# A change to a kernel

A Trainium2 kernel in raw Bass. Each change is traced through the code before it is run; then its result is given, and at the end why.

## The inputs

From the reference program:

~~~python
D_MODEL = 1024
BATCH = 1
SEQ = 256
DEPTH = 1
NSA_HEADS = 8
NSA_KV_GROUPS = 2
NSA_GROUP = NSA_HEADS // NSA_KV_GROUPS
NSA_HEAD_DIM = 64
ROPE_DIM = NSA_HEAD_DIM // 4
ROPE_THETA = 500000.0
CMP_BLOCK = 32
CMP_STRIDE = 16
CMP_HIDDEN = 256
SLC_BLOCK = 64
SLC_TOPK = 16
WINDOW = 512
Q_BLOCK = 128
RET_HEADS = 4
RET_QK_DIM = 128
RET_V_DIM = 256
RET_CHUNK = 128
RET_ROPE_THETA = 10000.0
D_FF = 2816
CONV_WIDTH = 3
EPS = 1e-6
NEG = -1e30
NSA_Q_W = NSA_HEADS * NSA_HEAD_DIM
NSA_KV_W = NSA_KV_GROUPS * NSA_HEAD_DIM
RET_QK_W = RET_HEADS * RET_QK_DIM
RET_V_W = RET_HEADS * RET_V_DIM
IN_SPLITS = (NSA_Q_W, 6 * NSA_KV_W, 3 * NSA_HEADS, RET_QK_W, RET_QK_W, RET_V_W, RET_V_W, 2 * D_MODEL)
IN_PROJ_W = sum(IN_SPLITS)
DEPTH_2 = 2
N_HEADS_A = 8
D_COMP_A = 32
D_V_A = 2 * D_COMP_A
WIDTH_A = N_HEADS_A * D_V_A
ROPE_DIMS = D_COMP_A // 4
WIDTH_B = 512
CONV_WIDTH_2 = 31
N_GROUPS_C = 4
GROUP_C = 128
WIDTH_C = N_GROUPS_C * GROUP_C
N_BRANCH = 3
def setup_inputs(seed=0):
    out = dict(first_inputs(seed))
    for name, value in second_inputs(seed + 1).items():
        if name != "x":
            out[name + "_2"] = value
    return out
def setup_inputs(seed=0):
    import zlib
    import numpy as np
    out = dict(_drawn_inputs(seed))
    spreads = {}
    factors = {'cmp_pe_k': 8.0,
     'cmp_pe_v': 8.0,
     'ret_gn_w': 6.322,
     'norm_ffn_w': 2.777,
     'ffn_conv_b': 4.691,
     'qnorm_g_2': 5.899,
     'knorm_g_2': 6.627,
     'lambda_q1_2': 8.0,
     'lambda_q2_2': 5.48,
     'subln_g_2': 6.386,
     'conv_b_2': 3.434,
     'conv_ln_g_2': 5.611,
     'conv_ln_b_2': 6.351,
     'b_gate_2': 8.0,
     'norm2_g_2': 3.185}
    for name, (base, spread) in spreads.items():
        noise = np.random.default_rng([zlib.crc32(name.encode()), seed]).standard_normal(out[name].shape)
        drawn = base * np.exp(spread * noise) if base else spread * noise
        out[name] = jnp.asarray(drawn.astype(out[name].dtype))
    for name, factor in factors.items():
        out[name] = (out[name] * factor).astype(out[name].dtype)
    return out
~~~

## The kernel

This version passes the check below. Parts that the changes do not touch are left out, as marked.

~~~python
import math
from contextlib import ExitStack
import numpy as np
import concourse.bass as bass
from concourse import mybir
F32 = mybir.dt.float32
R32 = mybir.dt.float32r
BF16 = mybir.dt.bfloat16
ALU = mybir.AluOpType
ACT = mybir.ActivationFunctionType
AXX = mybir.AxisListType.X
D = 1024
# ... lines 13 to 16 left out
NFT = FF // 128
CW = 2048
NRAW, NHI, AHEAD = 6, 4, 3
def cols(*spans):
    return [c for a, n in spans for c in range(a, a + n)]
def chunk_plan():
# ... lines 23 to 63 left out
        for f in range(NFT):
            wide(f"up{l + 1}_{f}", "w_ffn_in_2", l, cols((128 * f, 128), (FF + 128 * f, 128)), 8, 8)
        wide(f"dn{l + 1}", "w_ffn_out_2", l, cols((0, 1024)), NFT, 2)
    return plan, units
GATES = (8, 9, 10, 11, 0, 1, 2, 3, 4, 5, 6, 7)
SMALL = [
    ("ident", 128), ("mhalf", 16), ("gain0", 8), ("ropen", 64), ("ones", 128), ("madd", 32), ("m01", 32), ("bm", 8),
    ("w2k", 128), ("w2v", 128), ("pe", 32), ("fconv", 4 * 2 * NFT),
    ("gcol", 24), ("lam", 256), ("qkg", 128), ("subg", 128), ("cw", 248), ("cvec", 24), ("bg", 48), ("rope4", 32),
]
NEARLY = 216
SOFF, _n = {}, 0
for _name, _w in SMALL:
    SOFF[_name] = (_n, _w)
    _n += _w
# ... lines 79 to 85 stand in the diff
)
class Rehearsal:
    def call(self, *args, **named):
# ... lines 89 to 95 left out
    def wait_ge(self, sem, value):
        if self.passed.get(sem, 0) < value:
            self.passed[sem] = value
            self.op.wait_ge(SEM.get(sem), value)
SEM = {}
class Count:
    def __init__(self, known):
        self.known, self.value, self.now = known, {}, dict.fromkeys(SEMAPHORES, 0)
    def at(self, sem, *names, by=1):
        self.now[sem] += by
        self.name(sem, *names)
        return SEM.get(sem), by
# ... lines 108 to 111 left out
    def on(self, *name):
        return ("d_out", 0) if self.known is None else self.known[name]
# ... lines 114 to 123 left out
        before, self.holds[b], self.of[name] = self.holds[b], name, b
# ... lines 125 to 132 left out
def run(g):
    for _ in g:
        pass
# ... lines 136 to 139 left out
    for _ in range(n):
# ... lines 141 to 147 left out
def half(n):
    return slice(n * 512, n * 512 + 512)
def tok(tt):
    return slice(tt * 128, tt * 128 + 128)
# ... lines 152 to 155 left out
def rows_steps(u):
    c0, c1 = UNITS[u]
    yield "take", c0, 0, 0, 0
    for k in range(4):
        for tt in range(2):
            yield "mul", c0, k, k, tt
        yield "step", c0, 0, 0, 0
    yield "take", c1, 0, 0, 0
    for tt in range(2):
        for k in range(4):
            yield "mul", c1, k, 4 + k, tt
            if k == 3:
                yield "out", c1, 0, 0, tt
            if k % 2:
                yield "step", c1, 0, 0, 0
def held_steps(u, late):
    c = UNITS[u]
    yield "split", c[1], 0, 0, 0
    for n in range(16):
        tt, kg = n // 8, n % 8
        yield "at", n, 0, 0, 0
        if n == late:
            yield "split", c[0] + AHEAD, 0, 0, 0
        yield "mul", c[kg // 4], kg % 4, kg, tt
        if n == 11 and late:
            yield "split", c[1] + AHEAD, 0, 0, 0
        if kg == 7:
            yield "out", c[1], 0, 0, tt
PLAN, UNITS = chunk_plan()
# ... lines 185 to 191 left out
def place(nc, ctx):
    t = Tiles()
    base = 16640
    def at(name, kb, shape, dt=F32):
        n = int(np.prod(shape[1:])) * (2 if dt == BF16 else 4)
        assert base + int(kb * 1024) + n <= 229344, name
        return nc.alloc_sbuf_tensor_at(name, shape, dt, offset=base + int(kb * 1024))
    t.raw = [at(f"raw{i}", 8 * i, [128, CW]) for i in range(NRAW)]
    t.wlo = [at(f"wlo{i}", 8 * i, [128, CW], R32) for i in range(NRAW)]
    t.whi = [at(f"whi{i}", 48 + 8 * i, [128, CW], R32) for i in range(NHI)]
    t.x = at("x", 80, [128, 2, D])
    t.hh = at("hh", 88, [128, 8, 2, S], R32)
    t.hhi, t.hlo = t.hh[:, :, 0, :], t.hh[:, :, 1, :]
    t.gain = at("gain", 104, [128, D])
# ... lines 206 to 212 left out
    t.xn = [at(f"xn{i}", p + 74 + 4 * i, [128, D]) for i in range(2)]
    t.oah = at("oah", p, [128, 4, S], R32)
    t.oal = at("oal", p + 4, [128, 4, S], R32)
    n0 = p + 8
    t.qkv = [at(f"qkv{i}", n0 + 5.25 * i, [128, 1304]) for i in range(2)]
    t.qT = at("qT", n0 + 10.5, [128, 4, S])
    t.kT = at("kT", n0 + 30.5, [128, 2, 2, S])
# ... lines 220 to 225 stand in the diff
    t.Swl = at("Swl", n0 + 21, [128, 36, 32], R32)
    t.Hs = at("Hs", n0 + 28.5, [32, 512])
    t.Hg = at("Hg", n0 + 35, [128, 2, 2, 32])
# ... lines 229 to 243 left out
    t.zero = at("zero", r0 + 16, [128, 128], BF16)
# ... lines 245 to 262 left out
    t.rs = at("rs", p + 64, [128, S])
# ... lines 264 to 292 left out
    t.psum = ctx.enter_context(nc.psum_tensor("ps", [128, 8, 512], F32))
    t.ps = [t.psum[:, i, :] for i in range(8)]
    t.pb, t.sc, t.tp, t.ob = t.ps[0:4], t.ps[4:6], t.ps[6], t.ps[7]
    return t
def small(t, name):
    a, n = SOFF[name]
    return t.sm[:, a:a + n]
def weights(i, tile):
    kk = PLAN[i][4]
    return tile[:, 0:width(i)].rearrange("p (k n) -> p k n", k=kk)
# ... lines 303 to 305 left out
def sp_program(sp, t, ev, d):
    at, on = ev.at, ev.on
# ... lines 308 to 310 left out
    def load(sem, dst, src, *names):
        sp.op.dma_start(dst, src).then_inc(*at(sem, *names, by=16))
    def load_raw(i):
        if i >= NRAW:
            sp.wait_ge(*on("used", i - NRAW))
# ... lines 316 to 321 left out
    def row(i):
        return d["in_rows"][i:i + 1, :].to_broadcast([128, D])
    def stack_k(l):
        for tt in range(2):
            sp.wait_ge(*on("free", ("k", l, "T", tt)))
        sp.wait_ge(*on("k rest zero", l))
        for j in range(4):
            for r, src in enumerate((t.kh, t.kh, t.kl)):
                load("d_k", t.kst[32 * r:32 * r + 32, j, :, :].bitcast(F32), src[32 * j:32 * j + 32, :, :].bitcast(F32),
                     *([("k stack", l)] * (j + r == 5)))
    def stack_q(l):
        for tt in range(2):
            sp.wait_ge(*on("free", ("q", l, "T", tt)))
        for j in range(4):
            for r, src in enumerate((t.qh, t.ql, t.qh)):
# ... lines 337 to 343 stand in the diff
            load("d_x1", t.x[:, 1, :], d["in_x"][128:256, :], ("x", "in", 1, 0), ("x", "in", 1, 1))
        if i == 4:
            load("d_gain", t.gain[:, :], row(NORMS["n3"][1]), ("gain", "n3"))
        if i == 3:
            load("d_small2", t.sm[:, NEARLY:NSMALL], d["in_small"][:, NEARLY:NSMALL], ("small2",))
        if i == UNITS["up1_0"][0]:
            sp.wait_ge(*on("xn", "n3", 1, 1))
# ... lines 351 to 355 left out
        if i == 30:
            sp.wait_ge(*on("nsa ends", "pe"))
            sp.wait_ge(*on("nsa ends", "dve"))
# ... lines 359 to 362 left out
        for l in range(2):
            if i == UNITS[f"xf{l}"][0]:
                sp.wait_ge(*on("q ends", l, "pe"))
# ... lines 366 to 372 left out
    for tt, h in ((0, 0), (0, 1), (1, 0)):
# ... lines 374 to 380 left out
def pe_program(pe, t, ev, pb):
    at, on = ev.at, ev.on
    ident = small(t, "ident")
    w2 = [small(t, n).rearrange("p (h d) -> p h d", h=2) for n in ("w2k", "w2v")]
    def take_bank(name):
        b, before = pb.take(name)
        if before:
            pe.wait_ge(*on("free", before))
        return b
    def signalled(ins, names, sem="pe_weights"):
        if names:
            ins.then_inc(*at(sem, *names))
# ... lines 393 to 395 left out
        signalled(pe.op.matmul(o, sl, mh, start=False, stop=stop, skip_group_check=True), names)
    def product(o, a, b, start=True, stop=True, names=()):
        signalled(pe.op.matmul(o, a, b, start=start, stop=stop, skip_group_check=True), names, "pe_small")
    def fixed_bank(name, b):
        before = pb.fix(name, b)
        if before:
            pe.wait_ge(*on("free", before))
        return b
    def turned(name, after, src, n, b=None):
        b = take_bank(name) if b is None else fixed_bank(name, b)
        for w in after:
            pe.wait_ge(*on(*w))
# ... lines 408 to 420 stand in the diff
                    b[tt] = take_bank((u, tt))
                n = len(PLAN[i][2])
                wh, wl = weights(i, t.whi[i % NHI]), weights(i, t.wlo[i % NRAW])
                ends = [("got", u, tt)] if kg == 7 else []
                if tt == 1 and k == 3:
                    ends.append(("used", i))
                mul3(t.pb[b[tt]][:, 0:n], hi[:, kg, tok(tt)], lo[:, kg, tok(tt)], wh[:, k, :], wl[:, k, :],
                     kg == 0, kg == 7, ends)
            elif what == "step":
                yield
    def feats(u, hi, lo, nk, data=None):
        i = UNITS[u][0]
        wh, wl = weights(i, t.whi[i % NHI]), weights(i, t.wlo[i % NRAW])
        pe.wait_ge(*on("lo", i))
        pairs = len(PLAN[i][2]) // 256
        for p in range(pairs):
            for k in range(nk):
# ... lines 438 to 442 left out
                for f in range(2):
                    o = t.pb[b][:, f * S:f * S + S]
                    c = p * 256 + f * 128
                    first, last = k == 0 and f == 0, k == nk - 1
                    pe.op.matmul(o, wh[:, k, c:c + 128], hi[:, k, :], start=first, stop=False, skip_group_check=True)
                    pe.op.matmul(o, wh[:, k, c:c + 128], lo[:, k, :], start=False, stop=False, skip_group_check=True)
                    ins = pe.op.matmul(o, wl[:, k, c:c + 128], hi[:, k, :], start=False, stop=last,
                                       skip_group_check=True)
                if last:
                    ins.then_inc(*at("pe_weights", ("got", u, p), *([("used", i)] if p == pairs - 1 else [])))
                yield
    def wide_feats(u, b, data):
        i = UNITS[u][0]
        wh, wl = weights(i, t.whi[i % NHI]), weights(i, t.wlo[i % NRAW])
        pe.wait_ge(*on("lo", i))
        for f in range(2):
            fixed_bank((u, f), b + f)
        for k0 in range(0, 8, 2):
# ... lines 461 to 466 left out
            for k, o, c in pairs:
                ins = pe.op.matmul(o[:, 0:S], wl[:, k, c], t.hhi[:, k, :], start=False, stop=k == 7,
                                   skip_group_check=True)
            if k0 == 6:
                ins.then_inc(*at("pe_weights", ("got", u, 0), ("used", i)))
            yield
    def norm_turned(norm, tt, halves=(0, 1)):
        for h in halves:
            turned(("xT", norm, tt, h), [("xn", norm, tt, h)], t.xn[tt][:, half(h)], 4,
                   None if norm == "n0" else 4 + 2 * tt + h)
    def heads_turned(name, src, nblk, after, banks=None):
        for tt in range(2):
            for g in range(nblk // 4):
                turned((name, tt, g), [after(tt)], src[tt][:, half(g)], 4, banks and banks[tt])
    def x_turned(norm, tt, h):
        for k, n, b in late_groups(tt, h):
            turned(("xT", norm, tt, k), [("x", NORMS[norm][0], tt, h)], t.x[:, tt, k * 128:(k + n) * 128], n, b)
    def late_row(norm):
        for tt in range(2):
            pe.wait_ge(*on("rs wide", norm, tt))
        b = fixed_bank(("rsT", norm), 5)
        for tt in range(2):
            ins = pe.op.transpose(t.ps[b][:, tok(tt)], t.xn[tt][:, 0:128], ident)
# ... lines 490 to 502 stand in the diff
    x2 = t.tp[:, :].rearrange("p (v g s) -> p v g s", v=2, g=2)
    for tt in range(2):
        pe.wait_ge(*on("free", ("kv1", tt)))
# ... lines 506 to 516 left out
    for tt in range(2):
# ... lines 518 to 521 left out
    for kv, u in enumerate(("cmpk", "cmpv")):
        for w in (("Sw split",), ("Swl ident",)):
            pe.wait_ge(*on(*w))
        for c, i in enumerate(UNITS[u]):
            wh, wl = weights(i, t.whi[i % NHI]), weights(i, t.wlo[i % NRAW])
            pe.wait_ge(*on("lo", i))
            for j in range(8):
                jj = slice((kv * 16 + c * 8 + j) * 32, (kv * 16 + c * 8 + j) * 32 + 128)
                sh, sl = (s_[:, :, :].rearrange("p j c -> p (j c)")[:, jj] for s_ in (t.Swh, t.Swl))
                ends = [("used", i)] if j == 7 else []
# ... lines 532 to 536 left out
    for tt in range(2):
# ... lines 538 to 553 left out
        for hf in range(2):
# ... lines 555 to 558 left out
    for hf in range(2):
# ... lines 560 to 582 left out
        tt, hd = units[u]
# ... lines 584 to 605 left out
        tt, hd = units[u]
# ... lines 607 to 618 left out
        for tt in range(2):
# ... lines 620 to 675 left out
    def part_of(us, hi, lo, data):
        chunks = UNITS[us[0]] + UNITS[us[1]]
        banks = {}
        def part(n, ks, tt):
# ... lines 680 to 682 left out
            for k in ks:
                kg = n % 2 * 4 + k
# ... lines 685 to 688 left out
                ends = [("got", *group)] if kg == 7 else []
# ... lines 690 to 699 left out
        for tt in range(2):
# ... lines 701 to 709 left out
    def ffn(n, norm, after):
# ... lines 711 to 722 left out
        def down(i, k, kg, tt, hf, ends=()):
# ... lines 724 to 728 left out
            ends = list(ends) + ([("got", f"dn{n}", tt, hf)] if kg == NFT - 1 else [])
# ... lines 730 to 735 left out
        held = 3 if after else 2
# ... lines 737 to 750 left out
        for tt in range(2):
# ... lines 752 to 755 left out
    def layer(l, norm):
# ... lines 757 to 770 left out
        for n, tt in ((1, 1), (2, 1), (3, 0), (3, 1)):
# ... lines 772 to 781 left out
        def fourier():
            for g in range(5):
# ... lines 784 to 791 left out
                if g >= 1:
# ... lines 793 to 796 left out
                    o, T = (t.ob, t.tp)[k % 2], t.T12[k % 2]
# ... lines 798 to 802 left out
        def attention():
            yield
            for u in range(20):
# ... lines 806 to 827 left out
                if u < 16:
# ... lines 829 to 831 left out
                    pe.wait_ge(*on("q rest zero", l))
# ... lines 833 to 837 left out
        def after_attention():
# ... lines 839 to 851 left out
            for tt in range(2):
                pe.wait_ge(*on("cv rs", l, tt))
# ... lines 854 to 860 left out
        pb.give_back(3)
        for f in range(2):
            run(feats(f"pa{l}_{f}", t.ath, t.atl, 4, lambda k: [("free", (("at", l), tt, 0)) for tt in range(2)]))
        for f in range(2):
            run(feats(f"pb{l}_{f}", t.cvh, t.cvl, 4, lambda k: [("cv split", l)]))
        to_x(f"out{l}", 1, f"n{4 + 2 * l}")
# ... lines 867 to 873 stand in the diff
        return t.ps[pb.find(name)]
    upto = [0]
    def first_splits(i, *ks):
# ... lines 877 to 883 stand in the diff
            i = upto[0]
            upto[0] += 1
            act.wait_ge(*on("raw", i))
            if i >= NHI:
                act.wait_ge(*on("used", i - NHI))
            n = width(i)
            act.op.activation(t.whi[i % NHI][:, 0:n], t.raw[i % NRAW][:, 0:n], ACT.Copy).then_inc(
                *at("act_hi", ("hi", i)))
    def rows(u, out=None):
        for what, i, _, _, tt in rows_steps(u):
            if what == "take":
                splits(i + AHEAD)
            elif what == "out" and out:
                out(tt)
            elif what == "step":
                yield
    def held(u, late, out=None, hooks=None):
        for what, i, _, _, tt in held_steps(u, late):
            if what == "split":
                splits(i)
            elif what == "at" and i in (hooks or {}):
                hooks[i]()
            elif what == "out" and out:
                out(tt)
# ... lines 908 to 915 left out
    def copied(name, dst, src, got=None, scale=1.0):
        act.wait_ge(*on(*(got or name)))
        act.op.activation(dst, src, ACT.Copy, scale=scale).then_inc(*at("act_out", ("free", name)))
    def copied_rows(u, dst, scale=1.0, after=()):
        def out(tt):
            for w in after:
                act.wait_ge(*on(*w))
            n = dst(tt).shape[-1]
            copied((u, tt), dst(tt), bank((u, tt))[:, 0:n], ("got", u, tt), scale)
        return out
    def turned_out(name, dst):
        copied(name, dst, bank(name)[:, :].rearrange("p (k s) -> p k s", k=4))
    def upper(name, dst, src, *after):
        for w in after:
            act.wait_ge(*on(*w))
        act.op.activation(dst, src, ACT.Copy).then_inc(*at("act_small", name))
    def norm_squares(norm, tt, after=(), halves=(0, 1)):
# ... lines 933 to 940 left out
    def pair_squares(tt):
        act.wait_ge(*ev.mine("act_small"))
        for h in range(2):
            act.wait_ge(*on("x", "dn0", tt, h))
            act.op.activation(t.dump[:, 2 * h, :], t.x[:, tt, half(h)], ACT.Square, scale=1.0 / 32,
                              accum_out=st[:, 2 * tt + h:2 * tt + h + 1]).then_inc(*at("act_small"))
            act.wait_ge(*on("gained", tt, h))
# ... lines 948 to 967 stand in the diff
        for first, n, _ in late_groups(tt, h):
            name = ("xT", norm, tt, first)
            act.wait_ge(*on(*name))
            for j in range(n):
                k = first + j
                act.op.activation(t.hhi[:, k, tok(tt)], bank(name)[:, j * 128:j * 128 + 128], ACT.Copy,
                                  scale=gains[:, k:k + 1]).then_inc(*at("act_small", ("h hi", norm, tt, k)))
    def late_row(norm):
        name = ("rsT", norm)
        act.wait_ge(*on(*name))
        act.op.activation(t.rs[:, :], bank(name)[:, 0:S], ACT.Copy).then_inc(
            *at("act_out", ("rs row", norm), ("free", name)))
    def heads_upper(name, nblk, dst):
        for tt in range(2):
# ... lines 982 to 994 stand in the diff
    act.wait_ge(*on("small"))
    ident32 = small(t, "ident").rearrange("p (a b) -> p a b", b=32)
    act.op.activation(t.Swh[:, 32:36, :], ident32, ACT.Copy).then_inc(*at("act_small"))
    act.wait_ge(*on("Sw"))
    act.op.activation(t.Swh[:, 0:32, :], t.Sw[:, :, :, :].rearrange("p v j c -> p (v j) c"), ACT.Copy).then_inc(
        *at("act_small", ("Swh",)))
    act.op.activation(t.Swl[:, 32:36, :], ident32, ACT.Copy).then_inc(*at("act_small", ("Swl ident",)))
    run(g)
    act.wait_ge(*on("gates copied", 1))
    act.op.activation(st[:, 64:112], st[:, 64:112], ACT.Sigmoid).then_inc(*at("act_small", ("gates",)))
    g = rows("qr")
    steps(g, 5)
    for tt in range(2):
# ... lines 1008 to 1011 left out
    for kv, u in enumerate(("cmpk", "cmpv")):
# ... lines 1013 to 1016 left out
        act.wait_ge(*on("got", u))
# ... lines 1018 to 1023 left out
    def compressed(tt):
        act.wait_ge(*on("cs less max", tt))
        act.op.activation(t.cs[:, :, :], t.cs[:, :, :], ACT.Exp).then_inc(*at("act_small", ("cs exp", tt)))
# ... lines 1027 to 1030 left out
        tt, hd = units[u]
# ... lines 1032 to 1039 left out
    def probs_out(u):
# ... lines 1041 to 1044 left out
        act.op.activation(t.ET[u % 2][:, 0:n, :], t.tp[:, 0:n * 128].rearrange("p (k s) -> p k s", k=n),
                          ACT.Copy).then_inc(*at("act_out", ("ET", u)))
# ... lines 1047 to 1049 left out
        for tt in range(2):
# ... lines 1051 to 1064 left out
    def gate_out(f, after=()):
# ... lines 1066 to 1091 left out
        for _ in range(14):
# ... lines 1093 to 1121 left out
    def ffn(n, norm, after):
# ... lines 1123 to 1130 left out
        def out(f):
# ... lines 1132 to 1142 left out
            ps = bank((f"up{n}_{f}", 0))[:, :].rearrange("p (f s) -> p f s", f=2)
# ... lines 1144 to 1180 left out
    def layer(l, norm):
# ... lines 1182 to 1208 left out
        for tt in range(2):
# ... lines 1210 to 1275 left out
        def after_attention():
# ... lines 1277 to 1281 left out
            act.op.activation(t.csq[:, :, :], t.cv[:, :, :], ACT.Square).then_inc(*at("act_small", ("cv sq", l)))
# ... lines 1283 to 1291 left out
            for f in range(4):
                act.op.activation(t.csq[:, f, :], t.cv[:, f, :], ACT.Silu, scale=cvec[:, l, 1, f:f + 1],
                                  bias=cvec[:, l, 2, f:f + 1]).then_inc(*at("act_small", *([("cv silu", l)] * (f == 3))))
# ... lines 1295 to 1306 left out
def pool_program(pool, t, ev, pb):
    at, on = ev.at, ev.on
    st = t.st
    def power(name, o, a, after):
        pool.wait_ge(*on("small"))
        pool.wait_ge(*on(*after))
        pool.op.tensor_tensor(o, a, small(t, "mhalf")[:, 0:a.shape[-1]], ALU.pow).then_inc(*at("pool_small", name))
    def norm_power(norm, tt):
        power(("rs", norm, tt), st[:, 6 + tt:7 + tt], st[:, 4 + tt:5 + tt], ("mean", norm, tt))
    def start(norm, tt):
        if norm == "n3":
            power(("rs", norm, tt), st[:, 24 + 2 * tt:26 + 2 * tt], st[:, 20 + 2 * tt:22 + 2 * tt], ("mean", norm, tt))
        else:
            norm_power(norm, tt)
    pool.op.memset(t.zero[:, :], 0.0).then_inc(*at("pool_small", ("zero",)))
    pool.op.memset(t.mkb[:, :], 0.0).then_inc(*at("pool_small"))
    pool.wait_ge(*ev.mine("pool_small"))
    pool.op.affine_select(out=t.mkb[:, :], in_=t.mkb[:, :], compare_op=ALU.is_ge, fill=NEG, base=0,
                          pattern=[[-1, 128]], channel_multiplier=1).then_inc(*at("pool_small", ("mkb",)))
    pool.op.memset(t.kcT[:, :, :], 0.0).then_inc(*at("pool_small"))
    pool.op.memset(t.cpT[:, :], 0.0).then_inc(*at("pool_small"))
    pool.op.memset(t.VC[:, :, :], 0.0).then_inc(*at("pool_small", ("rest zero",)))
    def split(i):
        pool.wait_ge(*on("raw", i))
        pool.wait_ge(*on("hi", i))
        for k in range(4):
            pool.op.tensor_tensor(t.wlo[i % NRAW][:, half(k)], t.raw[i % NRAW][:, half(k)],
                                  t.whi[i % NHI][:, half(k)].bitcast(F32), ALU.subtract).then_inc(
                *at("pool_lo", *([("lo", i)] if k == 3 else [])))
    for tt in range(2):
        norm_power("n0", tt)
    pool.wait_ge(*on("Sw split"))
    for gr in range(2):
        pool.wait_ge(*ev.mine("pool_small"))
# ... lines 1341 to 1343 left out
        for tt in range(2):
# ... lines 1345 to 1350 left out
    for tt in range(2):
# ... lines 1352 to 1355 left out
    for tt in range(2):
# ... lines 1357 to 1361 left out
    def normed_and_roped(l, w, tt):
        n = 2 * (w == "k") + tt
        q = t.qn[n][:, :].rearrange("p (g d) -> p g d", d=32)
        ss, rs = st[:, 128 + 16 * n:144 + 16 * n], st[:, 192 + 16 * n:208 + 16 * n]
        power(("qk rs", l, w, tt), rs, ss, ("qk mean", l, w, tt))
        pool.wait_ge(*ev.mine("pool_small"))
        pool.op.tensor_tensor(q, q, bc(rs, [128, 16, 32], 2), ALU.mult).then_inc(*at("pool_small"))
        pool.wait_ge(*ev.mine("pool_small"))
# ... lines 1370 to 1373 left out
        pool.op.tensor_tensor(a, v, cosb.to_broadcast([128, 16, 8]), ALU.mult).then_inc(*at("pool_small"))
# ... lines 1375 to 1379 left out
        pool.op.tensor_tensor(v, a, b, ALU.add).then_inc(*at("pool_small", (w, l, "roped", tt)))
# ... lines 1381 to 1409 left out
        for tt in range(2):
# ... lines 1411 to 1414 left out
def dve_program(dve, t, ev, pb):
    at, on = ev.at, ev.on
    st = t.st
    upto = [0]
    def bank(name):
        return t.ps[pb.find(name)]
    def pair(name):
        return bank(name)[:, :].rearrange("p (f s) -> p f s", f=2)
    def await_own(sem="dve_small"):
        dve.wait_ge(*ev.mine(sem))
    def first_splits(i, *ks):
        for k in ks:
            dve.wait_ge(*on("raw", i, k))
            dve.wait_ge(*on("hi", i, k))
            dve.op.tensor_tensor(t.wlo[i][:, half(k)], t.raw[i][:, half(k)], t.whi[i][:, half(k)].bitcast(F32),
                                 ALU.subtract).then_inc(*at("dve_lo", ("lo", i, k), *([("lo", i)] if k == 3 else [])))
        upto[0] = i + 1
    def splits(last):
        while upto[0] <= min(last, len(PLAN) - 1):
# ... lines 1434 to 1438 left out
            dve.wait_ge(*on("hi", i))
            c = slice(0, width(i))
            dve.op.tensor_tensor(t.wlo[i % NRAW][:, c], t.raw[i % NRAW][:, c], t.whi[i % NHI][:, c].bitcast(F32),
                                 ALU.subtract).then_inc(*at("dve_lo", ("lo", i)))
    def rows(u, out=None, ahead=AHEAD):
        for what, i, _, _, tt in rows_steps(u):
            if what == "take":
                splits(i + ahead)
            elif what == "out" and out:
                out(tt)
            elif what == "step":
                yield
    def held(u, late, out=None, hooks=None):
        for what, i, _, _, tt in held_steps(u, late):
            if what == "split":
                splits(i)
            elif what == "at" and i in (hooks or {}):
                hooks[i]()
            elif what == "out" and out:
                out(tt)
# ... lines 1459 to 1470 left out
    def lower(names, dst, src, hi, after, sem="dve_out"):
        dve.wait_ge(*on(*after))
        dve.op.tensor_tensor(dst, src, hi.bitcast(F32), ALU.subtract).then_inc(*at(sem, *names))
    def copied(names, dst, src, *after):
        for w in after:
            dve.wait_ge(*on(*w))
        dve.op.tensor_copy(dst, src).then_inc(*at("dve_out", *names))
# ... lines 1478 to 1485 left out
                             ALU.add, ALU.add).then_inc(*at("dve_small", ("mean", norm, tt)))
    def norm_scaled(norm, tt):
        dst, rs = t.xn[tt], st[:, 6 + tt:7 + tt]
# ... lines 1489 to 1496 stand in the diff
        if norm == "n3":
            src, rs = dst, st[:, 25 + 2 * tt:26 + 2 * tt]
        for h in range(2):
            dve.op.scalar_tensor_tensor(dst[:, half(h)], src[:, half(h)], rs, t.gain[:, half(h)], ALU.mult,
                                        ALU.mult).then_inc(*at("dve_small", ("xn", norm, tt, h)))
    def gained(tt, h):
        await_own("dve_out")
        dve.wait_ge(*on("gain", "f3"))
        dve.op.tensor_tensor(t.xn[tt][:, half(h)], t.x[:, tt, half(h)], t.gain_f[:, half(h)], ALU.mult).then_inc(
# ... lines 1506 to 1517 left out
        dve.op.scalar_tensor_tensor(b, a, EPS, b, ALU.mult, ALU.add).then_inc(*at("dve_small", ("mean", norm, tt)))
    def first_result(tt):
        for h in range(2):
# ... lines 1521 to 1542 stand in the diff
            name = ("xT", norm, tt, first)
            dve.wait_ge(*on("h hi", norm, tt, first + n - 1))
            for j in range(n):
                k = first + j
                dve.op.scalar_tensor_tensor(t.hlo[:, k, tok(tt)], bank(name)[:, j * 128:j * 128 + 128],
                                            gains[:, k:k + 1], t.hhi[:, k, tok(tt)].bitcast(F32), ALU.mult,
                                            ALU.subtract).then_inc(
                    *at("dve_out", ("h k", norm, tt, k), *([("free", name)] * (j == n - 1))))
    def late_wide(norm):
        norm_mean(norm, 1)
        for tt in range(2):
            dve.wait_ge(*on("rs", norm, tt))
            dve.op.tensor_copy(t.xn[tt][:, 0:128], st[:, 6 + tt:7 + tt].to_broadcast([128, 128])).then_inc(
                *at("dve_small", ("rs wide", norm, tt)))
    def heads_lower(name, nblk, dlo, dhi):
        for tt in range(2):
            for g in range(nblk // 4):
                blk = slice(g * 4, g * 4 + 4)
                lower([("free", (name, tt, g))], dlo[:, blk, tok(tt)],
                      bank((name, tt, g))[:, :].rearrange("p (k s) -> p k s", k=4), dhi[:, blk, tok(tt)],
                      (name, "hi", tt, g))
    dve.wait_ge(*on("small"))
# ... lines 1565 to 1576 stand in the diff
        lo, hi = (tuple([slice(None)] * (len(shape) - 1) + [slice(a, a + 8)]) for a in (0, 8))
        await_own()
        dve.op.tensor_tensor(tmp1, v, cosb.to_broadcast(shape), ALU.mult).then_inc(*at("dve_small"))
        dve.op.tensor_tensor(tmp2[lo], v[hi], sinb[lo].to_broadcast(hs), ALU.mult).then_inc(*at("dve_small"))
        dve.op.tensor_tensor(tmp2[hi], v[lo], sinb[hi].to_broadcast(hs), ALU.mult).then_inc(*at("dve_small"))
        await_own()
        dve.op.tensor_tensor(v, tmp1, tmp2, ALU.add).then_inc(*at("dve_small", name))
    ropen = small(t, "ropen").rearrange("p (t a n) -> p t a n", t=2, a=2)
    gt = st[:, 64:112].rearrange("p (t n) -> p t n", t=2)
    def q_out(tt):
        dve.wait_ge(*on("free", ("q", tt)))
        tmp1, tmp2 = (st[:, o:o + 128].rearrange("p (h d) -> p h d", h=8) for o in (128, 256))
        rope(t.qkv[tt][:, 0:512].rearrange("p (h d) -> p h d", h=8)[:, :, 0:16],
             [ropen[:, tt, j, :].unsqueeze(1) for j in range(2)], tmp1, tmp2, [128, 8, 16], ("q roped", tt))
    def kv2_out(tt):
        dve.wait_ge(*on("free", ("kv1", tt)))
        dve.wait_ge(*on("free", ("kv2", tt)))
        tmp1, tmp2 = (st[:, o:o + 64].rearrange("p (a g d) -> p a g d", a=2, g=2) for o in (128, 256))
        rope(t.qkv[tt][:, 768:1280].rearrange("p (a g d) -> p a g d", a=2, g=4)[:, :, 0:2, 0:16],
# ... lines 1596 to 1602 stand in the diff
    dve.op.memset(t.Sw[:, :, :, 30:32], 0.0).then_inc(*at("dve_small"))
    x2 = t.tp[:, :].rearrange("p (v g s) -> p v g s", v=2, g=2)
    dve.wait_ge(*on("x2"))
    dve.wait_ge(*on("small2"))
    for kv in range(2):
        for hf in range(2):
# ... lines 1609 to 1616 left out
    def rotated(w):
        def out(tt):
            a, b = (m[:, :].rearrange("p (h d) -> p h d", h=4) for m in (t.ra[2 * (w == "kr") + tt], t.rb[tt]))
            ps = bank((w, tt))[:, :].rearrange("p (h d) -> p h d", h=4)
            dve.wait_ge(*on("got", w, tt))
# ... lines 1622 to 1624 left out
            dve.op.tensor_tensor(a, ps, bc(t.ctab[:, tt, 0:128], [128, 4, 128], 1), ALU.mult).then_inc(*at("dve_out"))
            dve.op.tensor_tensor(b[:, :, 0:64], ps[:, :, 64:128], bc(t.ctab[:, tt, 128:192], [128, 4, 64], 1),
                                 ALU.mult).then_inc(*at("dve_out"))
            dve.op.tensor_tensor(b[:, :, 64:128], ps[:, :, 0:64], bc(t.ctab[:, tt, 192:256], [128, 4, 64], 1),
                                 ALU.mult).then_inc(*at("dve_out", ("free", (w, tt))))
# ... lines 1630 to 1634 left out
    for tt in range(2):
# ... lines 1636 to 1642 left out
    await_own("dve_out")
    for hf in range(2):
        dve.op.tensor_copy(t.Hr[:, hf, :].rearrange("p (g r c) -> p g r c", g=2, r=4),
                           bc(t.Hg[:, 1, hf, 0:30].rearrange("p (g c) -> p g c", g=2), [128, 2, 4, 15], 2)).then_inc(
# ... lines 1647 to 1651 left out
    dve.wait_ge(*on("rest zero"))
# ... lines 1653 to 1660 left out
    def compressed(tt):
        madd, m01 = (small(t, n).rearrange("p (t c) -> p t c", t=2)[:, tt, 0:15] for n in ("madd", "m01"))
# ... lines 1663 to 1670 left out
        dve.op.tensor_reduce(mx, t.cs[:, :, :], AXX, ALU.max).then_inc(*at("dve_small"))
# ... lines 1672 to 1676 left out
        dve.op.tensor_reduce(l, t.cs[:, :, :], AXX, ALU.add).then_inc(*at("dve_small"))
# ... lines 1678 to 1681 left out
        dve.op.tensor_tensor(r, r, gates[:, tt, :, 0], ALU.mult).then_inc(*at("dve_small"))
# ... lines 1683 to 1697 left out
        tt, hd = units[u]
# ... lines 1699 to 1708 left out
    def values(u):
        tt, hd = units[u]
# ... lines 1711 to 1721 left out
        dst = heads_of(t.oa[tt][:, (hd - 3) * 64:(hd + 1) * 64])
        four = t.Tm[:, :].rearrange("p (h a d) -> p h a d", h=4, a=2)
        await_own("dve_out")
        dve.op.tensor_tensor(dst, dst, four[:, :, 0, :], ALU.add).then_inc(*at("dve_small"))
# ... lines 1726 to 1730 left out
        for tt in range(2):
# ... lines 1732 to 1783 left out
        for tt in range(2):
# ... lines 1785 to 1813 left out
            dve.op.tensor_tensor(m, m, t.gm[4 + f], ALU.add).then_inc(*at("dve_small", ("merged", "mo", 2 * f)))
# ... lines 1815 to 1852 left out
    def ffn(n, norm, after):
        def g_lower(f):
            lower([("g", n, f)], t.glo[:, f, :], t.fg[f % 2][:, :], t.ghi[:, f, :], ("g hi", n, f), "dve_small")
        def convolved(f):
            name = (f"up0_{f}", 0)
            u, ps = t.fu[f % 2], pair(name)
            dve.wait_ge(*on("fu biased", f))
            for j in (1, 2):
                for v in range(2):
                    ends = [("fu", 0, f), ("free", name)] if j + v == 3 else []
# ... lines 1863 to 1875 left out
                dve.op.tensor_tensor(u, u, rows_of, ALU.mult).then_inc(*at("dve_out", ("scaled", n, f)))
# ... lines 1877 to 1912 left out
        for hf in range(2):
# ... lines 1914 to 1921 left out
    def layer(l, norm):
# ... lines 1923 to 1935 left out
        dve.op.tensor_tensor(lp, lam[:, 0:4:2, :], lam[:, 1:4:2, :], ALU.mult).then_inc(*at("dve_small"))
        await_own()
        dve.op.tensor_reduce(nl[:, 0:2], lp, AXX, ALU.add).then_inc(*at("dve_small", ("lambda sums", l)))
# ... lines 1939 to 1948 left out
        def conv_some(n):
            for f, j in todo[:n]:
# ... lines 1951 to 1961 left out
                else:
                    ins = dve.op.scalar_tensor_tensor(t.cv[:, f, :] if j == 30 else acc, t.gp[:, f, j:j + S],
# ... lines 1964 to 1967 left out
        def qk_out(w, tt):
# ... lines 1969 to 1971 left out
            gain = small(t, "qkg").rearrange("p (l w d) -> p l w d", l=2, w=2)[:, l, int(w == "k"), :]
# ... lines 1973 to 1981 left out
        def qk_lower(w):
            for tt in range(2):
                name = (w, l, "T", tt)
                hi, lo = (t.qh, t.ql) if w == "q" else (t.kh, t.kl)
# ... lines 1986 to 1994 left out
        for tt in range(2):
# ... lines 1996 to 2005 left out
        for _ in rows(f"xf{l}"):
            conv_some(2)
        qk_lower("q")
        for _ in rows(f"v{l}", value_out(f"v{l}", t.v2[0][:, :], [])):
# ... lines 2010 to 2057 left out
        def after_attention():
# ... lines 2059 to 2061 left out
            ss, rs = st[:, 240:256], st[:, 256:272]
# ... lines 2063 to 2073 left out
            dve.op.tensor_tensor(o16, o16, bc(subg, [128, 16, 64], 1), ALU.mult).then_inc(*at("dve_small"))
            await_own()
            dve.wait_ge(*on("o2 rs", l))
            dve.op.tensor_tensor(o16, o16, bc(rs, [128, 16, 64], 2), ALU.mult).then_inc(
# ... lines 2078 to 2094 left out
        def branch_out(n, f):
            def out(p):
# ... lines 2097 to 2099 left out
                dve.wait_ge(*on("got", *name))
# ... lines 2101 to 2112 left out
        for f in range(2):
            run(feats(f"pb{l}_{f}", 4, branch_out(1, f)))
        mixed_lower(f"out{l}", 6, 1)
        to_x(f"out{l}", f"n{4 + 2 * l}")
        ffn(l + 1, f"n{4 + 2 * l}", None if l else "n5")
    layer(0, "n3")
# ... lines 2119 to 2125 stand in the diff
def program(nc, d):
    ctx = ExitStack()
    with ctx:
# ... lines 2129 to 2134 left out
        ev = Count(told.value)
# ... lines 2136 to 2145 left out
def _small(a):
    f = np.float32
    sm = np.zeros((128, NSMALL), f)
    def put(name, v):
        o, n = SOFF[name]
        v = np.asarray(v)
        v = v.reshape(v.shape[0], -1)
        assert v.shape[1] == n, (name, v.shape)
        sm[:v.shape[0], o:o + n] = v
    def every(v):
        return np.broadcast_to(np.asarray(v).reshape(1, -1), (128, np.asarray(v).size))
    put("ident", np.eye(128, dtype=f))
    put("ones", np.ones((128, 128), f))
    put("mhalf", np.full((128, 16), -0.5, f))
    put("gain0", a["norm_mix_w"][0].reshape(8, 128).T)
    def rope(dim, theta):
        half = dim // 2
        inv = np.power(f(theta), -np.arange(half, dtype=f) / f(half)).astype(f)
        ang = (np.arange(S, dtype=f)[:, None] * inv[None, :]).astype(f).astype(np.float64)
        c, s = np.cos(ang).astype(f), np.sin(ang).astype(f)
        t = np.stack([np.concatenate([c, c], 1), np.concatenate([-s, s], 1)], 1)
        return t.reshape(2, 128, 2, dim).transpose(1, 0, 2, 3)
    put("ropen", rope(16, 500000.0))
    put("rope4", rope(8, 500000.0))
# ... lines 2170 to 2199 left out
def kernel(**inputs):
# ... lines 2201 to 2205 left out
    rows = np.stack([a["norm_mix_w"][0], a["norm_ffn_w"][0], a["norm_final_w"],
# ... lines 2207 to 2218 left out
~~~

## The check

Each version is built for the chip and then run in the instruction-level simulator with its race detector on. The run must end, and the outputs must be finite and agree with the reference within bounds. A version can fail by a data race, a semaphore race, a deadlock, NaN or inf, wrong values, a read of memory that it has not written, or a refusal by the build. The simulator fills memory that was never written with NaN and refuses most reads of bytes that still belong to an earlier tile.

## Change 1, to the kernel above

~~~diff
--- before.py
+++ after.py
@@ -79,7 +79,7 @@
 NSMALL = _n
 SEMAPHORES = (
     "pe_weights", "pe_turned", "pe_small", "act_hi", "act_out", "act_small", "dve_lo", "pool_lo", "dve_out", "dve_small",
-    "pool_small", "d_raw0", "d_raw1", "d_raw2", "d_raw3", "d_raw4", "d_raw5", "d_x0", "d_x1", "d_small", "d_small2", "d_gain",
+    "pool_small", "d_raw0", "d_raw1", "d_raw2", "d_raw3", "d_raw4", "d_raw5", "d_x0", "d_x0b", "d_g0", "d_x1", "d_small", "d_small2", "d_gain",
     "d_dec", "d_ctab", "d_gnw", "d_gf", "d_cs", "d_cd", "d_out",
     "d_k", "d_q0", "d_q1", "d_q2", "d_q3",
     "d_first0", "d_first1", "d_first2", "d_first3", "d_second0", "d_second1", "d_second2", "d_second3",
@@ -220,6 +220,7 @@
     t.Ex = [at(f"Ex{i}", (n0 + 16.5, n0 + 18.5, n0 + 80)[i], [128, 2, S]) for i in range(3)]
     t.ET = [at(f"ET{i}", n0 + 20.5 + 2 * i, [128, 4, 128]) for i in range(2)]
     t.oa = [at(f"oa{i}", n0 + 24.5 + 2 * i, [128, 512]) for i in range(2)]
+    t.g0 = at("g0", n0 + 41, [1, D])
     t.Tm = at("Tm", n0 + 28.5, [128, 512])
     t.Sw = at("Sw", n0 + 30.5, [128, 2, 16, 32])
     t.Swh = at("Swh", n0 + 16.5, [128, 36, 32], R32)
@@ -337,7 +338,7 @@
                 load(f"d_q{j}", t.qst[32 * r:32 * r + 32, j:8:4, :, :].rearrange("p g c s -> p g (c s)").bitcast(F32),
                      src[32 * j:32 * j + 32, :, :].rearrange("p (g c) s -> p g (c s)", g=2).bitcast(F32),
                      *([("q stack", l, j)] * (r == 2)))
-    load("d_x0", t.x[:, 0, :], d["in_x"][0:128, :], ("x", "in", 0, 0), ("x", "in", 0, 1))
+    load("d_x0", t.x[:, 0, half(0)], d["in_x"][0:128, half(0)], ("x", "in", 0, 0))
     load("d_small", t.sm[:, 0:NEARLY], d["in_small"][:, 0:NEARLY], ("small",))
     for i in range(len(PLAN)):
         if i == 1:
@@ -408,13 +409,11 @@
         for j in range(n):
             ins = pe.op.transpose(t.ps[b][:, j * 128:j * 128 + 128], src[:, j * 128:j * 128 + 128], ident)
         ins.then_inc(*at("pe_turned", name))
-    def rows(u, hi, lo, data=None, walk=None, hooks=None):
+    def rows(u, hi, lo, data=None):
         b = {}
-        for what, i, k, kg, tt in walk or rows_steps(u):
-            if what == "at" and i in (hooks or {}):
-                hooks[i]()
+        for what, i, k, kg, tt in rows_steps(u):
             if what == "mul":
-                pe.wait_ge(*on("lo", i, k) if i < 2 else on("lo", i))
+                pe.wait_ge(*on("lo", i))
                 if data:
                     pe.wait_ge(*on(*data(kg, tt)))
                 if kg == 0:
@@ -490,13 +489,57 @@
         ins.then_inc(*at("pe_turned", ("rsT", norm)))
     def of_norm_feats(norm):
         return lambda k: [("h k", norm, tt, k) for tt in range(2)]
-    pe.wait_ge(*on("zero"))
-    for _ in range(52):
-        pe.op.matmul(t.ob[:, 0:128], t.zero[:, :], t.zero[:, :], start=True, stop=True, skip_group_check=True)
+    def zeros(n):
+        pe.wait_ge(*on("zero"))
+        for _ in range(n):
+            pe.op.matmul(t.ob[:, 0:128], t.zero[:, :], t.zero[:, :], start=True, stop=True, skip_group_check=True)
+    zeros(38)
     pe.wait_ge(*on("small"))
+    pe.wait_ge(*on("gain row"))
+    for hf in range(2):
+        b = fixed_bank(("gains", hf), 4 + hf)
+        product(t.ps[b][:, :], small(t, "ones")[0:1, :], t.g0[:, half(hf)], names=[("gains", hf)])
+    zeros(8)
     norm_turned("n0", 0)
     h = t.hhi, t.hlo
-    run(rows("q", *h, lambda k, tt: ("h k", "n0", tt, k), held_steps("q", 5), {5: lambda: norm_turned("n0", 1)}))
+    first = {tt: take_bank(("q", tt)) for tt in range(2)}
+    def first_rows(tt, kind, *ks):
+        for kg in ks:
+            i, k = UNITS["q"][kg // 4], kg % 4
+            pe.wait_ge(*on("h", "n0", tt, kg // 4) if kind == "data" else on("h hi", "n0", tt, kg // 4))
+            pe.wait_ge(*on("lo" if kind == "weights" else "hi", i, k))
+            a = (t.hlo if kind == "data" else t.hhi)[:, kg, tok(tt)]
+            w = weights(i, (t.wlo if kind == "weights" else t.whi)[i])[:, k, :]
+            ends = []
+            if kind == "weights" and kg == 7:
+                ends.append(("got", "q", tt))
+            if kind == "weights" and tt and k == 3:
+                ends.append(("used", i))
+            signalled(pe.op.matmul(t.pb[first[tt]][:, :], a, w, start=kind == "uppers" and kg == 0, stop=bool(ends),
+                                   skip_group_check=True), ends)
+    first_rows(0, "uppers", 0, 1)
+    first_rows(0, "weights", 0)
+    first_rows(0, "data", 0, 1)
+    first_rows(0, "weights", 1)
+    for kg in (2, 3):
+        first_rows(0, "uppers", kg)
+        first_rows(0, "data", kg)
+    first_rows(0, "weights", 2, 3)
+    for kg in (4, 5, 6):
+        first_rows(0, "uppers", kg)
+        first_rows(0, "data", kg)
+        if kg == 5:
+            first_rows(0, "weights", 4)
+    norm_turned("n0", 1)
+    first_rows(0, "weights", 5, 6)
+    for kind in ("uppers", "data", "weights"):
+        first_rows(0, kind, 7)
+    first_rows(1, "uppers", 0, 1, 2, 3)
+    first_rows(1, "data", 0, 1, 2, 3)
+    first_rows(1, "weights", 0, 1, 2, 3)
+    for kg in (4, 5, 6, 7):
+        for kind in ("uppers", "data", "weights"):
+            first_rows(1, kind, kg)
     run(rows("kv1", *h))
     g = rows("kv2", *h)
     steps(g, 4)
@@ -867,7 +910,7 @@
         ffn(l + 1, f"n{4 + 2 * l}", None if l else "n5")
     layer(0, "n3")
     layer(1, "n5")
-def act_program(act, t, ev, pb):
+def act_program(act, t, ev, pb, d):
     at, on = ev.at, ev.on
     st = t.st
     def bank(name):
@@ -877,7 +920,7 @@
         for k in ks:
             act.wait_ge(*on("raw", i, k))
             act.op.activation(t.whi[i][:, half(k)], t.raw[i][:, half(k)], ACT.Copy).then_inc(
-                *at("act_hi", ("hi", i, k), *([("hi", i)] if k == 3 else [])))
+                *at("act_hi", ("hi", i, k)))
         upto[0] = i + 1
     def splits(last):
         while upto[0] <= min(last, len(PLAN) - 1):
@@ -948,20 +991,11 @@
             act.op.activation(t.dump[:, 2 * h + 1, :], t.xn[tt][:, half(h)], ACT.Square, scale=1.0 / 32,
                               accum_out=st[:, 16 + 2 * tt + h:17 + 2 * tt + h]).then_inc(
                 *at("act_small", *([("squares", "n3", tt)] * h)))
-    def norm_upper(norm, tt):
-        for h in range(2):
+    def norm_upper(norm, tt, halves=(0, 1)):
+        for h in halves:
             name = ("xT", norm, tt, h)
             upper(("h hi", norm, tt, h), t.hhi[:, h * 4:h * 4 + 4, tok(tt)],
                   bank(name)[:, :].rearrange("p (k s) -> p k s", k=4), name)
-    def first_upper(tt):
-        for h in range(2):
-            name = ("xT", "n0", tt, h)
-            act.wait_ge(*on(*name))
-            for j in range(4):
-                k = 4 * h + j
-                act.op.activation(t.hhi[:, k, tok(tt)], bank(name)[:, j * 128:j * 128 + 128], ACT.Copy,
-                                  scale=small(t, "gain0")[:, k:k + 1]).then_inc(
-                    *at("act_small", ("h hi", "n0", tt, k)))
     def late_upper(norm, tt, h):
         gains = small(t, "gcol")[:, 8 * LATE.index(norm):8 * LATE.index(norm) + 8]
         act.wait_ge(*on("small2"))
@@ -982,13 +1016,16 @@
             for g in range(nblk // 4):
                 upper((name, "hi", tt, g), dst[:, g * 4:g * 4 + 4, tok(tt)],
                       bank((name, tt, g))[:, :].rearrange("p (k s) -> p k s", k=4), (name, tt, g))
+    act.op.dma_start(t.x[:, 0, half(1)], d["in_x"][0:128, half(1)]).then_inc(*at("d_x0b", ("x", "in", 0, 1), by=16))
+    act.op.dma_start(t.g0[:, :], d["in_rows"][0:1, :]).then_inc(*at("d_g0", ("gain row",), by=16))
     norm_squares("n0", 0)
-    first_splits(0, 0, 1)
-    first_upper(0)
+    for h in range(2):
+        first_splits(0, h)
+        norm_upper("n0", 0, (h,))
     first_splits(0, 2, 3)
     norm_squares("n0", 1)
     first_splits(1, 0, 1, 2, 3)
-    held("q", 5, copied_rows("q", lambda tt: t.qkv[tt][:, 0:512], 0.125), {5: lambda: first_upper(1)})
+    held("q", 5, copied_rows("q", lambda tt: t.qkv[tt][:, 0:512], 0.125), {5: lambda: norm_upper("n0", 1)})
     run(rows("kv1", copied_rows("kv1", lambda tt: t.qkv[tt][:, 512:1024])))
     g = rows("kv2", copied_rows("kv2", lambda tt: t.qkv[tt][:, 1024:1304]))
     steps(g, 4)
@@ -1489,8 +1526,10 @@
         dve.wait_ge(*on("rs", norm, tt))
         if norm == "n0":
             for h in range(2):
-                dve.op.tensor_scalar(dst[:, half(h)], t.x[:, tt, half(h)], rs, None, ALU.mult).then_inc(
-                    *at("dve_small", ("xn", norm, tt, h)))
+                dve.wait_ge(*on("gains", h))
+                dve.op.scalar_tensor_tensor(dst[:, half(h)], t.x[:, tt, half(h)], rs, bank(("gains", h))[:, :],
+                                            ALU.mult, ALU.mult).then_inc(
+                    *at("dve_small", ("xn", norm, tt, h), *([("free", ("gains", h))] * tt)))
             return
         dve.wait_ge(*on("gain", norm))
         src = t.x[:, tt, :]
@@ -1521,22 +1560,12 @@
             xs = t.x[:, tt, half(h)]
             dve.op.scalar_tensor_tensor(xs, xs, st[:, 24 + 2 * tt:25 + 2 * tt], t.gain_f[:, half(h)], ALU.mult,
                                         ALU.mult).then_inc(*at("dve_small", ("x", "f3", tt, h)))
-    def norm_lower(norm, tt):
-        for h in range(2):
+    def norm_lower(norm, tt, halves=(0, 1)):
+        for h in halves:
             name = ("xT", norm, tt, h)
             blk = slice(h * 4, h * 4 + 4)
             lower([("h", norm, tt, h), ("free", name)], t.hlo[:, blk, tok(tt)],
                   bank(name)[:, :].rearrange("p (k s) -> p k s", k=4), t.hhi[:, blk, tok(tt)], ("h hi", norm, tt, h))
-    def first_lower(tt):
-        for h in range(2):
-            name = ("xT", "n0", tt, h)
-            dve.wait_ge(*on("h hi", "n0", tt, 4 * h + 3))
-            for j in range(4):
-                k = 4 * h + j
-                dve.op.scalar_tensor_tensor(t.hlo[:, k, tok(tt)], bank(name)[:, j * 128:j * 128 + 128],
-                                            small(t, "gain0")[:, k:k + 1], t.hhi[:, k, tok(tt)].bitcast(F32), ALU.mult,
-                                            ALU.subtract).then_inc(
-                    *at("dve_out", ("h k", "n0", tt, k), *([("h", "n0", tt, h), ("free", name)] if j == 3 else [])))
     def late_lower(norm, tt, h):
         gains = small(t, "gcol")[:, 8 * LATE.index(norm):8 * LATE.index(norm) + 8]
         for first, n, _ in late_groups(tt, h):
@@ -1565,12 +1594,14 @@
     dve.op.tensor_copy(t.idb[:, :], small(t, "ident")).then_inc(*at("dve_small", ("idb",)))
     norm_mean("n0", 0)
     norm_scaled("n0", 0)
-    first_splits(0, 0, 1)
-    first_lower(0)
+    for h in range(2):
+        first_splits(0, h)
+        norm_lower("n0", 0, (h,))
     first_splits(0, 2, 3)
     norm_mean("n0", 1)
+    first_splits(1, 0)
     norm_scaled("n0", 1)
-    first_splits(1, 0, 1, 2, 3)
+    first_splits(1, 1, 2, 3)
     def rope(v, tables, tmp1, tmp2, shape, name):
         cosb, sinb = tables
         hs = [*shape[:-1], 8]
@@ -1596,7 +1627,7 @@
              [ropen[:, tt, j, :].unsqueeze(1).unsqueeze(1) for j in range(2)], tmp1, tmp2, [128, 2, 2, 16],
              ("k roped", tt))
         dve.op.tensor_copy(gt[:, tt, :], t.qkv[tt][:, 1280:1304]).then_inc(*at("dve_small", ("gates copied", tt)))
-    held("q", 5, q_out, {5: lambda: first_lower(1)})
+    held("q", 5, q_out, {5: lambda: norm_lower("n0", 1)})
     run(rows("kv1"))
     g = rows("kv2", kv2_out)
     steps(g, 4)
@@ -2119,7 +2150,7 @@
     layer(1, "n5")
 def programs(engines, t, ev, pb, d):
     pe_program(engines["pe"], t, ev, pb)
-    act_program(engines["act"], t, ev, pb)
+    act_program(engines["act"], t, ev, pb, d)
     dve_program(engines["dve"], t, ev, pb)
     pool_program(engines["pool"], t, ev, pb)
     sp_program(engines["sp"], t, ev, d)
~~~

### Trace

1. Hunks in order.
   - `SEMAPHORES`: adds `d_x0b` and `d_g0`.
   - `place`: adds `t.g0`, `[1, D]` fp32, 4096 bytes at `n0 + 41`.
   - SP: `d_x0` now loads only columns 0 to 511 of `t.x[:, 0]`.
   - PE `rows`: loses `walk`, `hooks` and the `i < 2` wait.
   - PE start: `zeros(38)`, two `gains` products into banks 4 and 5, `zeros(8)`, then `first_rows` for unit `q` in two banks of `t.pb`.
   - ACT: takes `d`; the plain `("hi", i)` name goes from `first_splits`; `first_upper` is replaced by `norm_upper` with halves; two DMAs are issued on ACT.
   - DVE: `norm_scaled` for n0 multiplies by bank 4 or 5; `first_lower` is replaced by `norm_lower` with halves; splits are reordered.
   - `programs`: passes `d`.

2. Input row 0 of x. SP loads `half(0)` under `("x", "in", 0, 0)`, and ACT loads `half(1)` under `("x", "in", 0, 1)` by 16 on `d_x0b`. Each DMA has its own semaphore and waits for the full 16, as the Trainium skill's DMA page asks. The body of `norm_squares` is left out, but both names still exist for it. DVE reads x only after `on("rs", "n0", 0)`, which comes through pool from the mean of the ACT squares. Nothing wrong shows here.

3. `t.g0` location. It occupies `n0+41` to `n0+45` KiB. Of the printed neighbours, `Hg` starts at `n0+35` and takes 512 bytes, `Sw` ends at `n0+34.5`, and `xn0` starts at `p+74 = n0+66`. Lines 229 to 243 are left out, so any later tenant of this space cannot be checked. The first writer is the ACT DMA, and PE waits for `on("gain row")` before reading.

4. Banks for the gains. `fixed_bank(("gains", hf), 4 + hf)` gives banks 4 and 5. Each product has one contraction row, M = 128 and N = 512 fp32, which fills exactly one 2 KiB bank. The filler matmuls write `t.ob`, bank 7. DVE waits on `("gains", h)` before reading, and `("free", ("gains", h))` is attached when tt = 1, after both reads of each bank in DVE order. The scalar_tensor_tensor has one PSUM tensor input and one SBUF tensor input, which is legal. Bank use closes.

5. Operands of the gains product: `product(t.ps[b][:, :], small(t, "ones")[0:1, :], t.g0[:, half(hf)], ...)`. Who writes `ones`? The `SMALL` offsets are:
   - ident 0 to 128
   - mhalf 128 to 144
   - gain0 144 to 152
   - ropen 152 to 216
   - ones 216 to 344

   `NEARLY = 216`. The first load is `t.sm[:, 0:NEARLY]` under `("small",)`, so it covers columns 0 to 215 and stops exactly before `ones`. The diff touches neither `SMALL` nor `NEARLY`.

6. Which load does bring `ones`? At `i == 3`, SP issues `load("d_small2", t.sm[:, NEARLY:NSMALL], ...)` under `("small2",)`. The waits on PE before the product are `on("zero")`, `on("small")` and `on("gain row")`, plus whatever `fixed_bank` adds for an earlier holder. `zero` comes from a pool memset, `small` from `d_small`, and `gain row` from `d_g0` issued on ACT. None follows the completion of `d_small2`.

7. Could program order help? `d_small` is issued before `d_small2` on SP, and its completion says nothing about a later DMA. By the Trainium skill's DMA page, only the full increment of a DMA's own semaphore says its data landed. The other two waits come from other engines. So the write of `t.sm[0:1, 216:344]` and the PE read are unordered.

8. What does the schedule look like? SP issues x0 half, small, the pieces of chunk 0, x1, chunks 1 and 2, then small2. The first chunks need no `used` wait, since that starts at `i >= NRAW`. Full chunks are 128 by 2048 fp32, 1 MiB each. The product wants only about 110 KB of small, a 4 KiB row and 38 short matmuls, so it is ready early, most likely with `d_small2` queued or in flight. The read then meets bytes not yet written as well as an unordered write. If NaN were read, gains, `xn` and everything after would be NaN. The unordered pair exists on every schedule.

9. Was the wait present before? The old n0 path used `gain0` at columns 144 to 152, inside the first load, and never read `ones` here. The new read moves a small2 constant ahead of its wait; the DVE `small2` wait stands later, at the `Sw` work.

10. `first_rows` accumulation. For tt = 0 the first matmul is uppers with kg = 0, `start=True`; all later ones have start False. Every kg from 0 to 7 has uppers, data and weights once: weights 0; 1; 2, 3; 4; 5, 6; 7. The last is weights 7, which stops and signals `("got", "q", 0)`. For tt = 1, weights 3 and 7 also signal `used` for the two chunks. Complete.

11. A cycle? Weights 4 waits `("lo", 1, 0)`. DVE runs `first_splits(1, 0)` before `norm_scaled("n0", 1)`, and ACT produces `("hi", 1, 0)` after `norm_squares("n0", 1)`, with no PE wait between the two in the printed part. `norm_turned("n0", 1)` then needs `xn` for tt = 1, which needs gains already made. The q banks are taken ahead of the second transposes, whose earlier holders are freed by `norm_lower("n0", 0, ...)`. No cycle is visible.

12. Removed names. The plain `("hi", i)` for i below 2 has no printed reader: the printed `splits` start at 2 after `first_splits`. `("h k", "n0", ...)` was read only by the removed data lambda. `kv1` waits on plain `("lo", i)`, published by the general splits. These close.

13. Weighing. The decisive fault is the PE read of `small(t, "ones")[0:1, :]` guarded by `small`, while `d_small2` writes it with nothing between them. It is the first real product in the kernel. The same fault could be reported as a read of unwritten bytes, or as NaN in the gains, if those checks speak first. With the race detector on and the DMA likely outstanding, a data race on SBUF is the expected report.

Verdict before the run: it fails with a data race (chance of passing: 3 in 100).

### Result

The version read memory that it had not written, or went out of bounds.

~~~text
RuntimeError: Attempt to read data for sbuf tensor sm_68 (id: 25) accessed memory that's uninitialized
~~~

## Why change 1 failed

Another version passed the same check. Against the failing version:

~~~diff
--- before.py
+++ after.py
@@ -67,11 +67,11 @@
     return plan, units
 GATES = (8, 9, 10, 11, 0, 1, 2, 3, 4, 5, 6, 7)
 SMALL = [
-    ("ident", 128), ("mhalf", 16), ("gain0", 8), ("ropen", 64), ("ones", 128), ("madd", 32), ("m01", 32), ("bm", 8),
+    ("ident", 128), ("mhalf", 16), ("ropen", 64), ("ones", 128), ("madd", 32), ("m01", 32), ("bm", 8),
     ("w2k", 128), ("w2v", 128), ("pe", 32), ("fconv", 4 * 2 * NFT),
     ("gcol", 24), ("lam", 256), ("qkg", 128), ("subg", 128), ("cw", 248), ("cvec", 24), ("bg", 48), ("rope4", 32),
 ]
-NEARLY = 216
+NEARLY = 208
 SOFF, _n = {}, 0
 for _name, _w in SMALL:
     SOFF[_name] = (_n, _w)
@@ -221,6 +221,7 @@
     t.ET = [at(f"ET{i}", n0 + 20.5 + 2 * i, [128, 4, 128]) for i in range(2)]
     t.oa = [at(f"oa{i}", n0 + 24.5 + 2 * i, [128, 512]) for i in range(2)]
     t.g0 = at("g0", n0 + 41, [1, D])
+    t.row1 = at("row1", n0 + 45, [1, 128])
     t.Tm = at("Tm", n0 + 28.5, [128, 512])
     t.Sw = at("Sw", n0 + 30.5, [128, 2, 16, 32])
     t.Swh = at("Swh", n0 + 16.5, [128, 36, 32], R32)
@@ -494,12 +495,13 @@
         for _ in range(n):
             pe.op.matmul(t.ob[:, 0:128], t.zero[:, :], t.zero[:, :], start=True, stop=True, skip_group_check=True)
     zeros(38)
-    pe.wait_ge(*on("small"))
     pe.wait_ge(*on("gain row"))
+    pe.wait_ge(*on("row1"))
     for hf in range(2):
         b = fixed_bank(("gains", hf), 4 + hf)
-        product(t.ps[b][:, :], small(t, "ones")[0:1, :], t.g0[:, half(hf)], names=[("gains", hf)])
+        product(t.ps[b][:, :], t.row1[:, :], t.g0[:, half(hf)], names=[("gains", hf)])
     zeros(8)
+    pe.wait_ge(*on("small"))
     norm_turned("n0", 0)
     h = t.hhi, t.hlo
     first = {tt: take_bank(("q", tt)) for tt in range(2)}
@@ -1356,6 +1358,7 @@
         else:
             norm_power(norm, tt)
     pool.op.memset(t.zero[:, :], 0.0).then_inc(*at("pool_small", ("zero",)))
+    pool.op.memset(t.row1[:, :], 1.0).then_inc(*at("pool_small", ("row1",)))
     pool.op.memset(t.mkb[:, :], 0.0).then_inc(*at("pool_small"))
     pool.wait_ge(*ev.mine("pool_small"))
     pool.op.affine_select(out=t.mkb[:, :], in_=t.mkb[:, :], compare_op=ALU.is_ge, fill=NEG, base=0,
@@ -2188,7 +2191,6 @@
     put("ident", np.eye(128, dtype=f))
     put("ones", np.ones((128, 128), f))
     put("mhalf", np.full((128, 16), -0.5, f))
-    put("gain0", a["norm_mix_w"][0].reshape(8, 128).T)
     def rope(dim, theta):
         half = dim // 2
         inv = np.power(f(theta), -np.arange(half, dtype=f) / f(half)).astype(f)
~~~

The gains product reads `small(t, "ones")[0:1, :]`. In `SMALL`, ident 128, mhalf 16, gain0 8 and ropen 64 sum to 216, so `ones` occupies columns 216 to 343. The load under `("small",)` writes only `t.sm[:, 0:NEARLY]`, with `NEARLY = 216`. Column 216 onward arrives with `d_small2`, issued at `i == 3` after earlier loads.

Before the product PE waits on `zero`, `small` and `gain row`, none of which follows `d_small2`. Likely the product ran before those bytes were written, and the check on `sm` stopped it. The message names the tensor but neither instruction nor columns.

The repair takes the ones from `t.row1`, which Pool fills by `memset(t.row1[:, :], 1.0)`, and adds `pe.wait_ge(*on("row1"))`. That cures the fault. Dropping `gain0` and setting `NEARLY = 208` (128 + 16 + 64) is bookkeeping: `ones` still starts at the boundary, but this product no longer reads it.

The rule that unwritten bytes may as a rule not be read comes from the check and the message. A chip could be harmed too (not run): the Trainium skill's DMA page says only the full increment of a DMA's semaphore shows its data landed, so the matmul could multiply the gain row by stale bytes.

The trace in hindsight. Steps 5 to 7 found the cause with correct arithmetic; a wrong turn is in step 13 and the verdict. Step 8 rightly said the read would meet "bytes not yet written as well as an unordered write", yet step 13 chose "a data race on SBUF" by assuming, unchecked, that the detector would speak first.

The printed order, which step 8 had set out, pointed the other way. `d_small2` is issued only at `i == 3`, behind the x half, `d_small` and the loads of three chunks of up to 128 × 2048 fp32, 1 MiB each. PE needs about 110 KB of `small`, a 4 KiB row and 38 short matmuls. With the bytes unwritten at the read, the check for unwritten memory can object at once, before the write exists to race with.

Step 10 omits that `stop=bool(ends)` also sets stop at kg = 3 for tt = 1, in mid-group. The Trainium skill's PSUM page says `last_mm` has no observable effect on hardware, so nothing follows from it there. The trace named no second fault.

To carry over. When a change reads a constant from a buffer loaded in parts, sum the offsets and find the semaphore of the part that holds it. If the missing wait belongs to the buffer's first write and that load is issued well after the read is ready, expect a read of unwritten memory rather than a race report.
